# A change to a kernel

A Trainium2 kernel in Tile. Each change is traced through the code before it is run; then its result is given, and at the end why.

## The inputs

From the reference program:

~~~python
D_MODEL = 1024
BATCH = 1
SEQ = 512
DEPTH = 2
HEAD_DIM = 64
MIX_WIDTH = D_MODEL
FOX_HEADS = MIX_WIDTH // (4 * HEAD_DIM)
MOBA_HEADS = MIX_WIDTH // (4 * HEAD_DIM)
RWKV_HEADS = MIX_WIDTH // (2 * HEAD_DIM)
FOX_WIDTH = FOX_HEADS * HEAD_DIM
MOBA_WIDTH = MOBA_HEADS * HEAD_DIM
RWKV_WIDTH = RWKV_HEADS * HEAD_DIM
RWKV_DECAY_LORA = 64
RWKV_ICLR_LORA = 64
RWKV_GATE_LORA = 160
RWKV_GN_EPS = 64e-5
FOX_IN = 3 * FOX_WIDTH + FOX_HEADS
MOBA_IN = 3 * MOBA_WIDTH
RWKV_IN = 3 * RWKV_WIDTH + RWKV_DECAY_LORA + RWKV_ICLR_LORA + RWKV_GATE_LORA
IN_WIDTH = FOX_IN + MOBA_IN + RWKV_IN
FOX_QBLOCK = 128
MOBA_BLOCK = 256
MOBA_TOPK = 3
MOBA_QCHUNK = 32
ROPE_THETA = 500000.0
ROPE_DIM = HEAD_DIM // 4
FFN_DIM = 2816
MEM_LEN = 256
XATTN_HEADS = 4
XATTN_HEAD_DIM = 128
XATTN_WIDTH = XATTN_HEADS * XATTN_HEAD_DIM
NORM_EPS = 1e-6
kernel_name = 'hybrid_fox_rwkv7_moba_macaron'
~~~

The reference program's inputs, by name, type and shape:

~~~text
x: float32 [1, 512, 1024]
mem: float32 [1, 256, 1024]
positions: int32 [1, 512]
ffn1_norm: float32 [2, 1024]
ffn1_w_in: float32 [2, 1024, 5632]
ffn1_w_out: float32 [2, 2816, 1024]
mix_norm: float32 [2, 1024]
mix_w_in: float32 [2, 1024, 3364]
mix_w_out: float32 [2, 1024, 1024]
fox_f_bias: float32 [2, 4]
fox_q_gain: float32 [2, 64]
fox_k_gain: float32 [2, 64]
moba_q_gain: float32 [2, 64]
moba_k_gain: float32 [2, 64]
rwkv_mu: float32 [2, 1824]
rwkv_w0: float32 [2, 512]
rwkv_w2: float32 [2, 64, 512]
rwkv_a0: float32 [2, 512]
rwkv_a2: float32 [2, 64, 512]
rwkv_g2: float32 [2, 160, 512]
rwkv_k_k: float32 [2, 512]
rwkv_k_a: float32 [2, 512]
rwkv_r_k: float32 [2, 8, 64]
rwkv_ln_w: float32 [2, 512]
rwkv_ln_b: float32 [2, 512]
xattn_norm: float32 [2, 1024]
xattn_mem_norm: float32 [2, 1024]
xattn_w_q: float32 [2, 1024, 512]
xattn_w_kv: float32 [2, 1024, 1024]
xattn_q_gain: float32 [2, 128]
xattn_k_gain: float32 [2, 128]
xattn_w_out: float32 [2, 512, 1024]
ffn2_norm: float32 [2, 1024]
ffn2_w_in: float32 [2, 1024, 5632]
ffn2_w_out: float32 [2, 2816, 1024]
~~~

## The kernel

This version passes the check below. Parts that the changes do not touch are left out, as marked.

~~~python
import numpy as np
import concourse.bass as bass
from concourse import mybir
from concourse.masks import make_identity
F32 = mybir.dt.float32
F32R = mybir.dt.float32r
BF16 = mybir.dt.bfloat16
I32 = mybir.dt.int32
AF = mybir.ActivationFunctionType
ALU = mybir.AluOpType
AX = mybir.AxisListType
PSUM = bass.MemoryType.PSUM
P = 128
D = 1024
KC = D // P
# ... lines 16 to 23 stand in the diff
Z_LO = Z_R + 3 * 512
DECAY = float(np.exp(-0.5))
GN_EPS = 64e-5
INV_FREQ = [1.0, 0.1939227432012558, 0.03760603070259094, 0.007292664609849453, 0.0014142135623842478,
            0.00027424818836152554, 5.3182957344688475e-05, 1.0313385246263351e-05]
TWO_PI = 2 * np.pi
MAGIC = 1.5 * 2.0 ** 23
SAFE_PI = float(np.nextafter(np.float32(np.pi), np.float32(0)))
def _pi_parts():
# ... lines 33 to 36 left out
_INS = ['x', 'mem', 'positions', 'ffn1_norm', 'ffn1_w_in', 'ffn1_w_out', 'mix_norm', 'mix_w_in', 'mix_w_out',
        'fox_f_bias', 'fox_q_gain', 'fox_k_gain', 'moba_q_gain', 'moba_k_gain',
# ... lines 39 to 41 left out
H = (slice(0, 64), slice(64, 128))
def c3(ap):
    return ap.rearrange("p (c t) -> p c t", c=8)
def f32(ap):
    return ap.bitcast(F32)
class TagPool:
    def __init__(self, pool, bufs):
        self.pool, self.bufs = pool, bufs
    def tile(self, shape, dtype, name, tag):
        return self.pool.tile(shape, dtype, name=name, tag=tag, bufs=self.bufs.get(tag, 1))
class Trunk:
# ... lines 53 to 67 left out
    def split(self, v, gain=None):
# ... lines 69 to 74 left out
        nc.scalar.activation(hv, v, AF.Copy)
# ... lines 76 to 78 left out
        mm = self.nc.tensor.matmul
        mm(ps, lh, rh, start=start, stop=False)
        mm(ps, lh, rl, start=False, stop=False)
        mm(ps, ll, rh, start=False, stop=stop)
    def setup(self, const):
        nc, ins = self.nc, self.ins
        self.ident = const.tile([P, P], F32, name="ident")
# ... lines 86 to 88 left out
        rows = [('ffn1_norm', 8), ('mix_norm', 8), ('xattn_norm', 8), ('xattn_mem_norm', 8), ('ffn2_norm', 8),
# ... lines 90 to 99 left out
    def load_params(self, pool, pspool):
        nc, ins = self.nc, self.ins
        n = self.nparam
        for l in range(DEPTH):
            st = pool.tile([P, P], F32, name="pstage", tag="pstage")
# ... lines 105 to 120 left out
    def par(self, name, l, i=0):
        o = self.poff[name] + i
        return self.params[:, l, o:o + 1]
# ... lines 124 to 134 left out
        ps = pspool.tile([P, 512], F32, name="psx", tag="st")
# ... lines 136 to 143 left out
    def norm_chunk(self, m, pspool):
# ... lines 145 to 153 left out
        sq = pool.tile([P, S], F32, name="sq", tag="sq")
# ... lines 155 to 158 left out
        ps = pspool.tile([P, 512], F32, name="psx", tag="st")
# ... lines 160 to 173 left out
        self.nc.gpsimd.tensor_tensor(out, in_, self.mhalf.to_broadcast(list(in_.shape)), op=ALU.pow)
    def project_out(self, pspool, chunks, w, coef, after=None):
# ... lines 176 to 179 left out
            ps = pspool.tile([P, 512], F32, name="acc", tag="acc")
# ... lines 181 to 190 left out
        after = None
# ... lines 192 to 199 left out
                        ps = ap.tile([P, 512], F32, name="acc", tag="acc")
# ... lines 201 to 227 left out
        ps = pspool.tile([P, 512], F32, name="psx", tag="st")
# ... lines 229 to 234 left out
    def make_masks(self, const, tmp):
# ... lines 236 to 238 left out
        self.blk = const.tile([P, P], F32, name="blk")
# ... lines 240 to 245 left out
        self.gmask = const.tile([P, 2, 64], F32, name="gmask")
# ... lines 247 to 252 left out
        t1 = tmp.tile([P, 64], F32, name="lmask1", tag="lmask1", bufs=1)
        for h in range(4):
# ... lines 255 to 257 left out
            nc.gpsimd.affine_select(out=t1[r, c], in_=self.ones[r, :32], pattern=[[1, 32]], compare_op=ALU.is_ge,
                                    fill=0.0, base=-16, channel_multiplier=0)
            nc.gpsimd.affine_select(out=self.lmask[r, c], in_=t1[r, c], pattern=[[0, 32]], compare_op=ALU.is_ge,
                                    fill=0.0, base=15, channel_multiplier=-1)
        self.id64 = const.tile([P, 64], F32, name="id64")
# ... lines 263 to 287 left out
        d = self.dpar = const.tile([P, DEPTH, 13], F32, name="dpar")
# ... lines 289 to 295 left out
    def rope_tables(self, const, pool, pspool):
# ... lines 297 to 299 left out
        pf = pool.tile([NT, P], F32, name="posf", tag="posf")
        nc.vector.tensor_copy(pf, pi)
        ps = pspool.tile([P, 512], F32, name="psx", tag="st")
# ... lines 303 to 308 left out
        k = pool.tile([P, NT, 8], F32, name="kk", tag="kr")
        r = pool.tile([P, 2, NT, 8], F32, name="rr", tag="rr")
        nc.vector.tensor_scalar(k, ang, 1.0 / TWO_PI, MAGIC, op0=ALU.mult, op1=ALU.add)
        nc.vector.tensor_scalar(k, k, MAGIC, None, op0=ALU.subtract)
        src = ang
        for c in PI_PARTS:
            nc.vector.scalar_tensor_tensor(r[:, 0], k, -c, src, op0=ALU.mult, op1=ALU.add)
            src = r[:, 0]
        nc.vector.tensor_scalar(r[:, 1], r[:, 0], TWO_PI / 4, None, op0=ALU.add)
        nc.vector.tensor_scalar(k, r[:, 1], TWO_PI / 2, None, op0=ALU.is_gt)
        nc.vector.scalar_tensor_tensor(r[:, 1], k, -TWO_PI, r[:, 1], op0=ALU.mult, op1=ALU.add)
# ... lines 320 to 323 left out
        for i in range(2):
            c = slice(8 * i, 8 * i + 8)
            nc.vector.tensor_copy(self.sc[:, 0, :, c], sc[:, 1])
            nc.vector.tensor_scalar(self.sc[:, 1, :, c], sc[:, 0], 2.0 * i - 1, None, op0=ALU.mult)
    def zproj(self, pspool, wh, wl, m):
        ps = pspool.tile([P, 512], F32, name="acc", tag="acc")
# ... lines 330 to 332 left out
    def shift(self, ps, m, mu, out):
        nc = self.nc
        z = self.rw.tile([P, S + 1], F32, name="zt", tag="zt")
        nc.gpsimd.memset(z[:m, 0:1], 0.0)
        nc.vector.tensor_tensor(z[:m, 1:], ps[:m], self.rsb[:m], op=ALU.mult)
        nc.gpsimd.tensor_tensor(out, z[:m, 0:S], z[:m, 1:], op=ALU.subtract)
        nc.vector.scalar_tensor_tensor(out, out, mu, z[:m, 1:], op0=ALU.mult, op1=ALU.add)
    def rwkv_prep(self, l, ap, rp, at, ab):
        nc, rw = self.nc, self.rw
        w = self.ins['mix_w_in'][l]
        self.tw = rw.tile([P, S], F32, name="tw", tag="tw")
        ps = self.zproj(ap, *self.weights(w[:, Z_LO:Z_LO + P]), P)
        self.shift(ps, P, self.par('rwkv_mu', l, 12), self.tw)
        nc.scalar.activation(self.tw[0:64], self.tw[0:64], AF.Tanh)
        self.gs = []
        for i, m in ((0, P), (1, 32)):
            g = rw.tile([P, S], F32, name=f"gs{i}", tag=f"gs{i}")
            if i == 0:
                ps = self.zproj(ap, *self.weights(w[:, Z_LO + P:Z_LO + 256]), P)
            else:
                ps = self.zproj(ap, *self.weights(w[:, Z_LO + 256:Z_LO + 288], w[:, 768:772]), 36)
                self.fox_gates(l, ps, rp, at, ab)
            self.shift(ps, m, self.par('rwkv_mu', l, 13 + i)[:m], g[:m])
            nc.scalar.activation(g[:m], g[:m], AF.Tanh, scale=0.5)
            nc.vector.tensor_scalar(g[:m], g[:m], 0.5, 0.5, op0=ALU.mult, op1=ALU.add)
            self.gs.append(g)
    def fox_gates(self, l, ps, rp, at, ab):
        nc, rw = self.nc, self.rw
        fb = rw.tile([P, 1], F32, name="fb", tag="fb")
        with nc.allow_non_contiguous_dma(reason="four biases"):
            nc.scalar.dma_start(fb[32:36, :], self.ins['fox_f_bias'][l].unsqueeze(1))
# ... lines 364 to 370 stand in the diff
        nc.vector.tensor_copy(f, pf[:, :16])
        e = rw.tile([P, 16], F32, name="fe", tag="fe")
        nc.vector.scalar_tensor_tensor(e, f, -1.0, f, op0=ALU.mult, op1=ALU.min)
        nc.scalar.activation(e, e, AF.Exp)
        q = rw.tile([P, 16], F32, name="fq", tag="fq")
        nc.vector.tensor_scalar(q, e, 2.0, None, op0=ALU.add)
        nc.vector.reciprocal(q, q)
        nc.vector.tensor_tensor(e, e, q, op=ALU.mult)
        t2 = rw.tile([P, 16], F32, name="ft", tag="ft")
        nc.vector.tensor_tensor(t2, e, e, op=ALU.mult)
        nc.vector.tensor_scalar(q, t2, 1.0 / 15, None, op0=ALU.mult)
        for d in (13, 11, 9, 7, 5, 3):
            nc.vector.scalar_tensor_tensor(q, q, 1.0 / d, t2, op0=ALU.add, op1=ALU.mult)
# ... lines 384 to 390 stand in the diff
                                 start=u == 0, stop=u == t)
        cp = rw.tile([P, 3, 16], BF16, name="cp", tag="cp")
        nc.vector.tensor_copy(f, pc[:, :16])
        for i in range(3):
            nc.vector.tensor_copy(cp[:, i], f)
            if i < 2:
                nc.vector.tensor_tensor(f, f, cp[:, i], op=ALU.subtract)
        src = cp.rearrange("p i (t a h) -> p i t a h", t=NT, a=2)
        for dst, o, sg in ((self.cq, 0, 1.0), (self.ck, 3, -1.0)):
            pd = ab.tile([P, 2, 512], F32, name="sp", tag="sp")
            for a in range(2):
                tb = at.tile([P, NT, P], F32, name="p", tag="p" if a == 0 else "pT")
                nc.gpsimd.memset(tb, 1.0)
                for i in range(3):
                    nc.vector.tensor_scalar(tb.rearrange("p t (h c) -> p t h c", h=2)[:, :, :, o + i], src[:, i, :, a, :], sg, None,
                                            op0=ALU.mult)
                for t in range(NT):
                    nc.tensor.transpose(pd[:, a, t * P:(t + 1) * P], tb[:, t], self.ident)
            nc.vector.tensor_copy(dst, pd)
    def rwkv_z(self, l, hp, ap):
        w, rw = self.ins['mix_w_in'][l], self.rw
        krv = []
        for i, nm in ((1, "k"), (0, "r"), (2, "v")):
            c = Z_R + i * 512 + hp * P
            pz = self.zproj(ap, *self.weights(w[:, c:c + P]), P)
            out = rw.tile([P, S], F32, name="z" + nm, tag="z" + nm)
# ... lines 417 to 430 stand in the diff
        nc.scalar.dma_start(lw[0:64, :], self.ins['rwkv_w2'][l][:, ch])
        nc.scalar.dma_start(lw[64:128, :], self.ins['rwkv_a2'][l][:, ch])
# ... lines 433 to 448 stand in the diff
        Dt = rw.tile([P, 8, 65], F32, name="Dt", tag="Dt")
        nc.gpsimd.memset(Dt[:, :, 0:1], 1.0)
        nc.scalar.activation(Dt[:, :, 1:65], c3(L), AF.Exp)
        Di = rw.tile([P, S], F32, name="Di", tag="Di")
# ... lines 453 to 502 stand in the diff
        A = rw.tile([64, 16, 16], F32, name="A16", tag="A16")
        for q in range(4):
            d = slice(16 * q, 16 * q + 16)
            nc.sync.dma_start(A[d], scA.rearrange("h c s t -> (h c) s t")[:, d, d])
        I = rw.tile([64, 16, 16], F32, name="P16", tag="P16")
        tmp = rw.tile([64, 16, 16], F32, name="T16", tag="V2")
        nc.vector.tensor_copy(I, self.id16[0:64])
        for u in range(15, 0, -1):
            n = 16 - u
            nc.vector.tensor_tensor(tmp[:, 0:u, 0:n], A[:, 0:u, u:u + 1].to_broadcast([64, u, n]),
                                    I[:, u:u + 1, u:16].to_broadcast([64, u, n]), op=ALU.mult)
            nc.vector.tensor_tensor(I[:, 0:u, u:16], I[:, 0:u, u:16], tmp[:, 0:u, 0:n], op=ALU.subtract)
        for q in range(4):
            d = slice(16 * q, 16 * q + 16)
            nc.sync.dma_start(scP.rearrange("h c s t -> (h c) s t")[:, d, d], I[d])
        Pf = st["Pf"] = rw.tile([P, 8, 64], F32, name="Pf", tag="Pf")
# ... lines 519 to 543 stand in the diff
        for h in range(2):
            nc.gpsimd.tensor_tensor(A1[H[h]], G[H[h], h], self.lmask[H[h]].unsqueeze(1).to_broadcast([64, 8, 64]), op=ALU.mult)
        p0 = ps()
        for c in range(8):
            for h in range(2):
# ... lines 549 to 560 stand in the diff
                b0 = slice(64 * h, 64 * h + 32)
                mm(p3[b0, c, 0:32], Pf[b0, c, 0:32], V1[b0, c, 0:32], start=True, stop=True)
        p2 = ps()
        for c in range(8):
            for h in range(2):
                mm(p2[H[h], c, :], V1[H[h], c, :], Pf[H[h], c, :], start=True, stop=True)
        for h in range(2):
# ... lines 568 to 573 stand in the diff
            b0, b1 = slice(64 * h, 64 * h + 32), slice(64 * h + 32, 64 * h + 64)
# ... lines 575 to 651 stand in the diff
        nc.vector.tensor_scalar(var, var, 1.0 / 64, GN_EPS, op0=ALU.mult, op1=ALU.add)
        self.rsqrt(var, var)
        nc.vector.tensor_tensor(yc, yc, var.unsqueeze(2).to_broadcast([P, 8, 64]), op=ALU.mult)
        pyt = ps(1)[:, 0, :]
        for t in range(NT):
# ... lines 657 to 667 stand in the diff
            pss = [ap.tile([P, 512], F32, name="acc", tag="acc") for _ in range(2)]
            for t in range(NT):
                o = pss[t // 2][:, (t % 2) * 256:(t % 2) * 256 + 256]
                for i, (wh, wl) in enumerate(parts):
                    for kk in range(4):
                        k = 4 * i + kk
                        a, b = self.xh[:, k, t * P:(t + 1) * P], self.xl[:, k, t * P:(t + 1) * P]
                        mm = self.nc.tensor.matmul
                        mm(o, a, wh[:, kk, :], start=k == 0, stop=False)
                        mm(o, b, wh[:, kk, :], start=False, stop=False)
                        mm(o, a, wl[:, kk, :], start=False, stop=k == KC - 1)
            for t in range(NT):
                sink(t, pss[t // 2][:, (t % 2) * 256:(t % 2) * 256 + 256], u * 256, (u + 1) * 256)
    def values(self, l, col, ap, vt):
        def sink(t, ps, lo, hi):
            self.nc.scalar.activation(vt[:, t, :], ps, AF.Copy, scale=self.rs[:, t:t + 1])
        self.ztok(self.ins['mix_w_in'][l], col, (2,), ap, sink)
    def heads(self, w, col, u, ap, at, ab, dst, d, gain, pre=None):
        nc = self.nc
        n = NT * 256 // d
        q = at.tile([P, NT, 256], F32, name="p", tag="p")
        def sink(t, ps, lo, hi):
            nc.scalar.activation(q[:, t, :], ps, AF.Copy, scale=self.rs[:, t:t + 1])
        self.ztok(w, col, (u,), ap, sink)
        def finish():
            sq = at.tile([P, NT, 256], F32, name="pT", tag="pT")
            self.head_rms(at, q.rearrange("p t (h d) -> p (t h) d", d=d), sq.rearrange("p t (h d) -> p (t h) d", d=d), n, d)
            if pre is not None:
                pre(q, sq)
            ps = ab.tile([P, 2, 512], F32, name="sp", tag="sp")
            for a in range(2):
                for t in range(NT):
                    nc.tensor.transpose(ps[:, a, t * P:(t + 1) * P], q[:, t, a * P:(a + 1) * P], self.ident)
            if gain is None:
                nc.vector.tensor_copy(dst, ps)
            else:
                nc.scalar.activation(dst, ps, AF.Copy, scale=gain)
        return finish
    def head_rms(self, at, q3, sq3, n, d):
        nc = self.nc
        nc.gpsimd.tensor_tensor(sq3, q3, q3, op=ALU.mult)
        r = at.tile([P, 16], F32, name="hr", tag="hr")
        nc.vector.tensor_reduce(r[:, :n], sq3, axis=AX.X, op=ALU.add)
        nc.vector.tensor_scalar(r[:, :n], r[:, :n], 1.0 / d, EPS, op0=ALU.mult, op1=ALU.add)
        self.rsqrt(r[:, :n], r[:, :n])
        nc.vector.tensor_tensor(q3, q3, r[:, :n].unsqueeze(2).to_broadcast([P, n, d]), op=ALU.mult)
    def rope(self, l, i):
        nc = self.nc
        def pre(q, tmp):
            nc.vector.tensor_tensor(q.rearrange("p t (h d) -> p (t h) d", d=64), q.rearrange("p t (h d) -> p (t h) d", d=64),
                                    self.gm[:, i, :].unsqueeze(1).to_broadcast([P, 16, 64]), op=ALU.mult)
            x = q.rearrange("p t (h d) -> p t h d", d=64)[:, :, :, 0:16]
            m = tmp.rearrange("p t (i h d) -> p i t h d", i=4, d=16)
            c, s = (self.sc[:, j].unsqueeze(2).to_broadcast([P, NT, 4, 16]) for j in range(2))
            nc.vector.tensor_tensor(m[:, 0], x, c, op=ALU.mult)
            nc.vector.tensor_tensor(m[:, 1, :, :, 0:8], x[:, :, :, 8:16], s[:, :, :, 0:8], op=ALU.mult)
            nc.vector.tensor_tensor(m[:, 1, :, :, 8:16], x[:, :, :, 0:8], s[:, :, :, 8:16], op=ALU.mult)
            nc.vector.tensor_tensor(x, m[:, 0], m[:, 1], op=ALU.add)
        return pre
    def softmax_pt(self, at, bp, sp, n, scale=1.0):
# ... lines 728 to 732 left out
        sm = at.tile([P, 2], F32, name="sm", tag="sm")
# ... lines 734 to 737 left out
        pt = bp.tile([P, 2, 512], F32, name="sp", tag="sp")
# ... lines 739 to 747 left out
    def causal(self, at, bp, qT, kT, vt, t, pr, out, fox):
        nc = self.nc
        mm = nc.tensor.matmul
        n = (t + 1) * P
        tq = slice(t * P, n)
        sp = bp.tile([P, 2, 512], F32, name="sp", tag="sp")
        for h in range(2):
            mm(sp[:, h, :n], qT[H[h], pr, tq], kT[H[h], pr, :n], start=True, stop=False)
        if fox:
            for h in range(2):
                r = slice(64 * h, 64 * h + 6)
                mm(sp[:, h, :n], self.cq[r, pr, tq], self.ck[r, pr, :n], start=False, stop=False)
        for h in range(2):
            mm(sp[:, h, tq], self.identb, self.maskb, start=False, stop=True)
        pT = self.softmax_pt(at, bp, sp, n)
        po = bp.tile([P, 2, 512], F32, name="sp", tag="sp")[:, 0] if bp.bufs.get("po") is None else \
            bp.tile([P, 512], F32, name="po", tag="po")
        for h in range(2):
            c = slice((2 * pr + h) * 64, (2 * pr + h + 1) * 64)
            for j in range(t + 1):
                mm(po[H[h], :P], vt[:, j, c], pT[:, h, j, :], start=j == 0, stop=j == t)
        out(po[:, :P])
# ... lines 770 to 773 left out
    def mem_kv(self, l, kv, at, bp):
        nc = self.nc
        self.mkT = kv.tile([P, 4, 256], F32, name="mkT", tag="mkT")
        self.mv = kv.tile([P, 2, 512], F32, name="mv", tag="mv")
# ... lines 778 to 783 left out
        sq = mtk[:, 1, 0]
# ... lines 785 to 788 left out
        for k in range(0, KC, 2):
            ps = bp.tile([P, 512], F32, name="acc", tag="acc")
# ... lines 791 to 793 left out
            for i in range(2):
                g = self.par('xattn_mem_norm', l, k + i)
                src = ps[:, i * 256:(i + 1) * 256]
# ... lines 797 to 800 left out
        for u in range(4):
            ps = bp.tile([P, 512], F32, name="acc", tag="acc")
            parts = [self.weights(w[512 * i:512 * i + 512, u * 256:(u + 1) * 256]) for i in range(2)]
            for t in range(2):
                for i, (wh, wl) in enumerate(parts):
                    for kk in range(4):
                        k = 4 * i + kk
                        self.three(ps[:, t * 256:(t + 1) * 256], mh[:, k, t * P:(t + 1) * P], ml[:, k, t * P:(t + 1) * P],
                                   wh[:, kk, :], wl[:, kk, :], k == 0, k == KC - 1)
            dst = kt if u < 2 else self.mv
            for t in range(2):
                nc.scalar.activation(dst[:, t, (u % 2) * 256:(u % 2) * 256 + 256], ps[:, t * 256:(t + 1) * 256], AF.Copy,
                                     scale=ms[:, t:t + 1])
        for t in range(2):
            self.head_rms(at, kt[:, t, :].rearrange("p (h d) -> p h d", h=4),
                          mtk[:, 1, 1, t * 512:(t + 1) * 512].rearrange("p (h d) -> p h d", h=4), 4, P)
            ps = bp.tile([P, 512], F32, name="acc", tag="acc")
            for h in range(4):
                nc.tensor.transpose(ps[:, h * P:(h + 1) * P], kt[:, t, h * P:(h + 1) * P], self.ident)
            nc.vector.tensor_scalar(self.mkT[:, :, t * P:(t + 1) * P], ps.rearrange("p (h k) -> p h k", h=4),
                                    self.par('xattn_k_gain', l), None, op0=ALU.mult)
    def xattn(self, l, xp, bp):
        nc = self.nc
        mm = nc.tensor.matmul
        oh = xp.tile([P, 4, S], F32R, name="oh", tag="oh")
        ol = xp.tile([P, 4, S], F32R, name="ol", tag="ol")
        qTs, fin = [], []
        for u in range(2):
            qTs.append(xp.tile([P, 2, S], F32, name="xqT", tag="xqT"))
            fin.append(self.heads(self.ins['xattn_w_q'][l], 0, u, bp, xp, bp, qTs[u], P, self.par('xattn_q_gain', l)))
        for u in range(2):
            fin[u]()
            for t in range(NT):
                tq = slice(t * P, (t + 1) * P)
                sp = bp.tile([P, 2, 512], F32, name="sp", tag="sp")
                for i in range(2):
                    mm(sp[:, i, :256], qTs[u][:, i, tq], self.mkT[:, 2 * u + i, :], start=True, stop=True)
                pT = self.softmax_pt(xp, bp, sp, 256, scale=P ** -0.5)
                po = bp.tile([P, 512], F32, name="po", tag="po")
                for i in range(2):
                    h = 2 * u + i
                    for j in range(2):
                        mm(po[:, i * P:(i + 1) * P], self.mv[:, j, h * P:(h + 1) * P], pT[:, i, j, :], start=j == 0, stop=j == 1)
                src = po[:, :256].rearrange("p (h q) -> p h q", h=2)
                o = oh[:, 2 * u:2 * u + 2, tq]
                nc.scalar.activation(o, src, AF.Copy)
                nc.vector.tensor_tensor(ol[:, 2 * u:2 * u + 2, tq], src, f32(o), op=ALU.subtract)
        return oh, ol
    def mixer_and_xattn(self, l):
# ... lines 850 to 854 left out
        xt = self.xp.tile([P, KC, S], F32, name="qkT", tag="x")
        fq, fk, mq, mk = (xt[:, 2 * i:2 * i + 2, :] for i in range(4))
        with sb("raw") as raw:
            fv = raw.tile([P, NT, 256], F32, name="fv", tag="fv")
            mv = raw.tile([P, NT, 256], F32, name="mvv", tag="mvv")
            self.yr = raw.tile([P, 6, S], F32, name="yr", tag="yr")
            self.cq = raw.tile([P, 2, S], BF16, name="cq", tag="cq")
            self.ck = raw.tile([P, 2, S], BF16, name="ck", tag="ck")
            self.gm = raw.tile([P, 2, 64], F32, name="gm", tag="gm")
            for i, nm in enumerate(('moba_q_gain', 'moba_k_gain')):
# ... lines 865 to 916 stand in the diff
                with pp("bp") as bp_:
                    self.yh = yy.tile([P, KC, S], F32R, name="yh", tag="yh")
                    self.yl = yy.tile([P, KC, S], F32R, name="yl", tag="yl")
                    bp = TagPool(bp_, {"acc": 1, "po": 1, "sp": 3})
                    with sb("at") as at_:
                        at = TagPool(at_, {"p": 2, "pT": 2, "mx": 2, "sm": 2, "hr": 2})
                        def step(t, pr):
                            self.causal(at, bp, mq, mk, mv, t, pr,
                                        lambda ps: self.split_y(ps, 6 + pr, slice(t * P, (t + 1) * P)), False)
                        for k in range(6):
                            nc.scalar.activation(self.yh[:, k, :], self.yr[:, k, :], AF.Copy)
                            nc.gpsimd.tensor_tensor(self.yl[:, k, :], self.yr[:, k, :], f32(self.yh[:, k, :]), op=ALU.subtract)
                        for t in range(NT):
                            for pr in range(2):
                                step(t, pr)
                        self.mem_kv(l, kv, at, bp)
                with sb("sq") as sqp, pp("wo", 4) as ap, pp("wos", 2) as sp:
                    self.x = self.xp.tile([P, KC, S], F32, name="x", tag="x")
# ... lines 935 to 937 left out
                    self.project_out(ap, [(k, self.yh[:, k, :], self.yl[:, k, :]) for k in (2, 3, 4, 5, 0, 1, 6, 7)],
                                     self.ins['mix_w_out'][l], 1.0, lambda m: self.norm_chunk(m, sp))
                yy_.__exit__(None, None, None)
                with sb("xa") as xa_:
                    xp = TagPool(xa_, {"p": 3, "pT": 2, "mx": 2, "sm": 2, "hr": 2, "xqT": 2})
                    with pp("xb", 1) as xb_:
                        oh, ol = self.xattn(l, xp, TagPool(xb_, {"acc": 2, "po": 2, "sp": 2}))
                    with sb("sq") as sqp, pp("wo", 4) as ap, pp("wos", 2) as sp:
                        self.norm_begin('ffn2_norm', l, sqp)
                        self.project_out(ap, [(k, oh[:, k, :], ol[:, k, :]) for k in range(4)],
                                         self.ins['xattn_w_out'][l], 1.0, lambda m: self.norm_chunk(m, sp))
    def run(self):
        tc, nc = self.tc, self.nc
        with tc.tile_pool(name="const", bufs=1) as const, tc.tile_pool(name="xg", bufs=1) as self.xg, \
                tc.tile_pool(name="xs", bufs=1) as self.xp, \
                tc.tile_pool(name="small", bufs=1) as self.small, tc.tile_pool(name="w", bufs=1) as wp:
            self.wpool = TagPool(wp, {"wraw": 3, "whi": 3, "wlo": 3})
            self.setup(const)
            self.x = self.xp.tile([P, KC, S], F32, name="x", tag="x")
            self.scx = self.tc.dram_tile([KC, P, S], F32, name="scx")
# ... lines 958 to 993 left out
~~~

## The check

Each version is built for the chip and then run in the instruction-level simulator with its race detector on. The run must end, and the outputs must be finite and agree with the reference within bounds. A version can fail by a data race, a semaphore race, a deadlock, NaN or inf, wrong values, a read of memory that it has not written, or a refusal by the build. The simulator fills memory that was never written with NaN and refuses most reads of bytes that still belong to an earlier tile. Tile gives a tile its slot at its first write; tiles of one tag take their slots in the order in which the code first writes them, while other ready work may be reordered; a deadlock over slots is found when the kernel is built. The race detector takes semaphore waits and drains, with what follows from them, as order. Queue order serves between TensorE's matmuls and transposes, except in the row-tile case below; on another engine it does not order a compute instruction's write after an earlier compute instruction's read, whatever the distance. It also counts as data races, when nothing orders them, two engines on one PSUM bank and 32-partition quadrant, reads included; two matmuls from different row tiles of one tiling mode into one bank and quadrant; and two Pool instructions in which different Q7 cores both read or both write the same 16 partitions, the cores being counted from each operand's start partition. A wait on an engine's compute instruction covers its earlier compute instructions. Most reads of SBUF or PSUM bytes last written under another tensor's name are refused, padding included.

## Change 1, to the kernel above

~~~diff
--- before.py
+++ after.py
@@ -16,8 +16,9 @@
 S = 512
 NT = S // P
 DEPTH = 2
-RW = {"e": 3, "tk1": 2, "tk2": 3, "zv": 2, "Pf": 2, "DC": 2}
-RP = {"acc": 2, "el": 1, "t1": 1, "t2": 2, "sp": 1}
+CHAIN, STEPS = 3000, 1500
+RW = {"e": 3, "tk1": 2, "tk2": 3, "zr": 2, "Pf": 2, "DC": 2, "N": 2}
+RP = {"acc": 2, "t": 4, "sp": 1}
 FF = 2816
 EPS = 1e-6
 Z_R = 772 + 768
@@ -364,7 +365,7 @@
         fz = rw.tile([P, S], F32, name="fz", tag="e")
         nc.vector.tensor_tensor(fz[32:36], ps[32:36], self.rsb[32:36], op=ALU.mult)
         nc.vector.tensor_scalar(fz[32:36], fz[32:36], fb[32:36], None, op0=ALU.add)
-        pf = rp.tile([P, 512], F32, name="t1", tag="t1")
+        pf = self.bank(1)[:, 0]
         for t in range(NT):
             nc.tensor.transpose(pf[:, t * 4:t * 4 + 4], fz[32:36, t * P:(t + 1) * P], self.ident[32:36, 32:36])
         f = rw.tile([P, 16], F32, name="f", tag="f")
@@ -384,7 +385,7 @@
         nc.vector.scalar_tensor_tensor(q, q, 1.0, e, op0=ALU.add, op1=ALU.mult)
         nc.vector.tensor_scalar(f, f, 0.0, None, op0=ALU.min)
         nc.vector.scalar_tensor_tensor(f, q, -2.0, f, op0=ALU.mult, op1=ALU.add)
-        pc = rp.tile([P, 512], F32, name="t1", tag="t1")
+        pc = self.bank(1)[:, 0]
         for t in range(NT):
             for u in range(t + 1):
                 nc.tensor.matmul(pc[:, t * 4:t * 4 + 4], self.upper if u == t else self.ones, f[:, u * 4:u * 4 + 4],
@@ -417,14 +418,13 @@
             self.shift(pz, P, self.par('rwkv_mu', l, 4 * i + hp), out)
             krv.append(out)
         return krv
-    def rwkv_scaled(self, l, hp, krv, rp):
-        nc, rw = self.nc, self.rw
+    def bank(self, c=8):
+        return self.tp.tile([P, 512], F32, name="t", tag="t").rearrange("p (c t) -> p c t", c=c)
+    def rwkv_scaled(self, l, hp, st):
+        nc, rw, ps = self.nc, self.rw, self.bank
         mm, tr = nc.tensor.matmul, nc.tensor.transpose
         ch = slice(hp * P, hp * P + P)
-        k, r, v = krv
-        st = {"v": v}
-        def ps():
-            return rp.tile([P, 512], F32, name="el", tag="el")
+        k, r, v = st["krv"]
         def e():
             return rw.tile([P, S], F32, name="e", tag="e")
         lw = rw.tile([P, P], F32, name="lw", tag="lw")
@@ -433,16 +433,23 @@
         kkg = self.par('rwkv_k_k', l, hp)
         sq = e()
         nc.scalar.activation(sq, k, AF.Square, scale=kkg)
-        pn = ps()
+        pn = ps(1)
         for t in range(NT):
-            mm(pn[:, 2 * t:2 * t + 2], sq[:, t * P:(t + 1) * P], self.blk[:, 63:65], start=True, stop=True)
+            mm(pn[:, 0, 2 * t:2 * t + 2], sq[:, t * P:(t + 1) * P], self.blk[:, 63:65], start=True, stop=True)
         rn = rw.tile([P, 8], F32, name="rn", tag="rn")
-        nc.vector.tensor_scalar(rn, pn[:, :8], 1e-24, None, op0=ALU.max)
+        nc.vector.tensor_scalar(rn, pn[:, 0, :8], 1e-24, None, op0=ALU.max)
         self.rsqrt(rn, rn)
-        pw = ps()
+        yield
+        pw = ps(1)[:, 0]
         mm(pw, lw[0:64, :], self.tw[0:64, :], start=True, stop=True)
         ld = e()
         nc.scalar.activation(ld, pw, AF.Tanh, scale=0.5, bias=self.dpar[:, l, hp:hp + 1])
+        yield
+        pa = ps(1)[:, 0]
+        mm(pa, lw[64:128, :], self.tw[64:128, :], start=True, stop=True)
+        a = rw.tile([P, S], F32, name="a", tag="a")
+        nc.scalar.activation(a, pa, AF.Tanh, scale=0.5, bias=self.dpar[:, l, 4 + hp:5 + hp])
+        yield
         nc.vector.tensor_scalar(ld, ld, -0.5 * DECAY, -0.5 * DECAY, op0=ALU.mult, op1=ALU.add)
         L = e()
         nc.vector.tensor_tensor_scan(L, self.cmask, ld, 0.0, op0=ALU.mult, op1=ALU.add)
@@ -453,50 +460,50 @@
         nc.scalar.activation(Di, L, AF.Exp, scale=-1.0)
         DC = st["DC"] = rw.tile([P, 8, 1], F32, name="DC", tag="DC")
         nc.vector.tensor_copy(DC, Dt[:, :, 64:65])
-        pa = ps()
-        mm(pa, lw[64:128, :], self.tw[64:128, :], start=True, stop=True)
-        a = rw.tile([P, S], F32, name="a", tag="a")
-        nc.scalar.activation(a, pa, AF.Tanh, scale=0.5, bias=self.dpar[:, l, 4 + hp:5 + hp])
         nc.vector.tensor_scalar(a, a, 0.5, 0.5, op0=ALU.mult, op1=ALU.add)
         rx = e().rearrange("p (g d) -> p g d", g=8)
         nc.vector.tensor_copy(rx, rn.unsqueeze(2).to_broadcast([P, 8, 64]))
-        pb = ps()
+        pb = ps(1)[:, 0]
         for t in range(NT):
             tr(pb[:, t * P:(t + 1) * P], rx[:, 2 * t:2 * t + 2, :].rearrange("p a b -> p (a b)"), self.ident)
         kk = e()
         nc.vector.scalar_tensor_tensor(kk, k, kkg, pb, op0=ALU.mult, op1=ALU.mult)
+        yield
         u = e()
         nc.vector.tensor_scalar(u, a, self.par('rwkv_k_a', l, hp), self.dpar[:, l, 8 + hp:9 + hp], op0=ALU.mult, op1=ALU.add)
         nc.gpsimd.tensor_tensor(k, k, u, op=ALU.mult)
         nc.vector.tensor_tensor(a, a, kk, op=ALU.mult)
         b = a
-        E = st["E"] = rw.tile([P, 8, 2, 64], F32, name="E", tag="E")
+        ER = st["ER"] = rw.tile([P, 8, 2, 64], F32, name="ER", tag="ER")
         B = st["B"] = rw.tile([P, 8, 2, 64], F32, name="B", tag="B")
-        for h in range(2):
-            nc.vector.tensor_tensor(E[H[h], :, h, :], c3(kk[H[h]]), Dt[H[h], :, 0:64], op=ALU.mult)
+        nc.vector.tensor_tensor(ER[:, :, 0, :], c3(kk), Dt[:, :, 0:64], op=ALU.mult)
+        for h in range(2):
             nc.vector.tensor_tensor(B[H[h], :, h, :], c3(b[H[h]]), c3(Di[H[h]]), op=ALU.mult)
             nc.vector.tensor_tensor(B[H[h], :, 1 - h, :], c3(k[H[h]]), c3(Di[H[h]]), op=ALU.mult)
-        for h in range(2):
-            nc.scalar.activation(E[H[h], :, 1 - h, :], c3(v[H[h]]), AF.Copy)
-        R = st["R"] = rw.tile([P, 8, 64], F32, name="R", tag="R")
-        nc.vector.tensor_tensor(R, c3(r), Dt[:, :, 1:65], op=ALU.mult)
+        nc.vector.tensor_tensor(ER[:, :, 1, :], c3(r), Dt[:, :, 1:65], op=ALU.mult)
         nc.vector.scalar_tensor_tensor(r, r, self.par('rwkv_r_k', l, hp), k, op0=ALU.mult, op1=ALU.mult)
-        pbn = ps()
+        pbn = ps(1)[:, 0]
         mm(pbn, self.blk, r, start=True, stop=True)
-        nc.vector.tensor_tensor(v, v, pbn, op=ALU.mult)
-        return st
-    def rwkv_inverse(self, l, hp, st, rp):
-        nc, rw = self.nc, self.rw
-        mm, tr = nc.tensor.matmul, nc.tensor.transpose
-        E, B, R, DC = st["E"], st["B"], st["R"], st["DC"]
-        def ps(c=8):
-            return rp.tile([P, 512], F32, name="t1", tag="t1").rearrange("p (c t) -> p c t", c=c)
+        nc.vector.tensor_tensor(r, v, pbn, op=ALU.mult)
+        st["bv"] = r
+        yield
+    def rwkv_gram(self, l, hp, st):
+        nc, rw, ps = self.nc, self.rw, self.bank
+        mm = nc.tensor.matmul
+        ER, B = st["ER"], st["B"]
         G = st["G"] = rw.tile([P, 2, 8, 64], F32, name="G", tag="G")
-        for h in range(2):
-            pg = ps()
-            for c in range(8):
-                mm(pg[:, c, :], B[H[h], c].rearrange("p a b -> p (a b)"), E[H[h], c, h, :], start=True, stop=True)
-            nc.vector.tensor_tensor(G[:, h], pg, self.gmask[:, 0:1, :].to_broadcast([P, 8, 64]), op=ALU.mult)
+        N = st["N"] = rw.tile([P, 2, 8, 64], F32, name="N", tag="N")
+        for q in range(2):
+            pg = [ps(4).rearrange("p c (i t) -> p c i t", i=2) for _ in range(2)]
+            for c in range(4):
+                for h in range(2):
+                    mm(pg[h][:, c].rearrange("p i t -> p (i t)"), B[H[h], 4 * q + c].rearrange("p a b -> p (a b)"),
+                       ER[H[h], 4 * q + c].rearrange("p a b -> p (a b)"), start=True, stop=True)
+            for i, dst in ((0, G), (1, N)):
+                for h in range(2):
+                    nc.vector.tensor_tensor(dst[:, h, 4 * q:4 * q + 4, :], pg[h][:, :, i],
+                                            self.gmask[:, i:i + 1, :].to_broadcast([P, 4, 64]), op=ALU.mult)
+            yield
         scA, scP = self.scA[hp % 2], self.scP[hp % 2]
         for h in range(2):
             nc.sync.dma_start(scA[h].rearrange("c s t -> s c t"), G[H[h], h])
@@ -519,25 +526,44 @@
         for h in range(2):
             nc.sync.dma_start(Pf[H[h]], scP[h].rearrange("c s t -> s c t"))
         yield
-        N = st["N"] = rw.tile([P, 2, 8, 64], F32, name="N", tag="N")
-        for h in range(2):
-            pg = ps()
-            for c in range(8):
-                mm(pg[:, c, :], B[H[h], c].rearrange("p a b -> p (a b)"), R[H[h], c, :], start=True, stop=True)
-            nc.vector.tensor_tensor(N[:, h], pg, self.gmask[:, 1:2, :].to_broadcast([P, 8, 64]), op=ALU.mult)
-        B2 = B.rearrange("p c a b -> p c (a b)")
-        nc.gpsimd.tensor_tensor(B2, B2, DC.to_broadcast([P, 8, P]), op=ALU.mult)
-        BT = st["BT"] = rw.tile([P, 8, P], F32, name="BT", tag="BT")
-        self.rwkv_rows(BT, B, ps)
-        KV = st["KV"] = rw.tile([P, 8, P], F32, name="KV", tag="KV")
-        self.rwkv_rows(KV, E, ps)
+    def rwkv_rows(self, l, hp, st):
+        nc, rw, ps = self.nc, self.rw, self.bank
+        mm, tr = nc.tensor.matmul, nc.tensor.transpose
+        ER, B, G, v = st["ER"], st["B"], st["G"], st["krv"][2]
+        KX = st["KX"] = rw.tile([P, 8, 2, 64], F32, name="KX", tag="KX")
+        KV = st["KV"] = rw.tile([P, 8, 2, 64], F32, name="KV", tag="KV")
+        pk = ps()
+        for c in range(8):
+            for h in range(2):
+                mm(pk[H[h], c, :], ER[H[h], c, 0, :], self.id64[H[h]], start=True, stop=True)
+        nc.scalar.activation(KX[:, :, 0, :], pk, AF.Copy)
+        yield
+        pv = ps()
+        for c in range(8):
+            for h in range(2):
+                mm(pv[H[1 - h], c, :], v[H[h], c * 64:c * 64 + 64], self.id64[H[h]], start=True, stop=True)
+        for h in range(2):
+            nc.scalar.activation(KV[H[1 - h], :, h, :], pv[H[1 - h]], AF.Copy)
+        yield
         px = ps()
         for c in range(8):
             for h in range(2):
-                o = H[1 - h]
-                mm(px[H[h], c, :], G[o, h, c, :], KV[o, c, H[h]], start=True, stop=True)
-        X = st["X"] = rw.tile([P, 8, 64], F32, name="X", tag="X")
-        nc.scalar.activation(X, px, AF.Copy)
+                mm(px[H[h], c, :], G[H[1 - h], h, c, :], KV[H[1 - h], c, h, :], start=True, stop=True)
+        nc.scalar.activation(KX[:, :, 1, :], px, AF.Copy)
+        yield
+        B2 = B.rearrange("p c a b -> p c (a b)")
+        nc.gpsimd.tensor_tensor(B2, B2, st["DC"].to_broadcast([P, 8, P]), op=ALU.mult)
+        BT = st["BT"] = rw.tile([P, 8, P], F32, name="BT", tag="BT")
+        for q in range(2):
+            pk = ps(4)
+            for c in range(4):
+                tr(pk[:, c, :], B2[:, 4 * q + c], self.ident)
+            nc.scalar.activation(BT[:, 4 * q:4 * q + 4], pk, AF.Copy)
+            yield
+    def rwkv_inverse(self, l, hp, st):
+        nc, rw, ps = self.nc, self.rw, self.bank
+        mm = nc.tensor.matmul
+        G, Pf = st["G"], st["Pf"]
         def tk():
             return rw.tile([P, 8, 64], F32, name="tk1", tag="tk1")
         A1 = tk()
@@ -549,12 +575,14 @@
                 mm(p0[H[h], c, :], Pf[H[h], c, :], self.id64[H[h]], start=True, stop=True)
         Tf = tk()
         nc.scalar.activation(Tf, p0, AF.Copy)
+        yield
         p1 = ps()
         for c in range(8):
             for h in range(2):
                 mm(p1[H[h], c, :], A1[H[h], c, :], Tf[H[h], c, :], start=True, stop=True)
         V1 = tk()
         nc.scalar.activation(V1, p1, AF.Copy)
+        yield
         p3 = ps()
         for c in range(8):
             for h in range(2):
@@ -568,6 +596,7 @@
             b0 = slice(64 * h, 64 * h + 32)
             nc.vector.tensor_tensor(Tf[b0, :, 0:32], Tf[b0, :, 0:32], p3[b0, :, 0:32], op=ALU.subtract)
         nc.vector.tensor_tensor(Pf, Pf, p2, op=ALU.subtract)
+        yield
         p4 = ps(16)
         V2 = rw.tile([P, 8, 32], F32, name="V2", tag="V2")
         for h in range(2):
@@ -575,77 +604,79 @@
             for c in range(8):
                 mm(p4[b1, c, :], G[b0, h, c, 32:64], Tf[b0, c, 0:32], start=True, stop=True)
             nc.scalar.activation(V2[b1], p4[b1, 0:8], AF.Copy)
+        yield
         p5 = ps(16)
         for h in range(2):
             b0, b1 = slice(64 * h, 64 * h + 32), slice(64 * h + 32, 64 * h + 64)
             for c in range(8):
                 mm(p5[b0, c, :], V2[b1, c, :], Pf[b1, c, 32:64], start=True, stop=True)
             nc.scalar.activation(Pf[b0, :, 32:64], p5[b0, 0:8], AF.Copy, scale=-1.0)
-    def rwkv_rows(self, dst, src, ps):
+        yield
+    def rwkv_transitions(self, l, hp, st):
+        nc, rw, ps = self.nc, self.rw, self.bank
+        mm = nc.tensor.matmul
+        DC, N, BT, KX, KV, Pf = (st[n] for n in ("DC", "N", "BT", "KX", "KV", "Pf"))
+        def tk():
+            return rw.tile([P, 8, 64], F32, name="tk2", tag="tk2")
+        Ac = st["Ac"] = tk()
+        nc.gpsimd.tensor_tensor(Ac, self.id64.unsqueeze(1).to_broadcast([P, 8, 64]), DC.to_broadcast([P, 8, 64]), op=ALU.mult)
+        W1 = tk()
         for q in range(2):
-            pk = ps(4)
+            pw = ps(4)
+            c4 = slice(4 * q, 4 * q + 4)
             for c in range(4):
-                self.nc.tensor.transpose(pk[:, c, :], src[:, 4 * q + c].rearrange("p a b -> p (a b)"), self.ident)
-            self.nc.scalar.activation(dst[:, 4 * q:4 * q + 4], pk, AF.Copy)
-    def rwkv_states(self, l, hp, st, rp):
-        nc, rw = self.nc, self.rw
+                for h in range(2):
+                    mm(pw[H[h], c, :], Pf[H[h], 4 * q + c, :], KX[H[h], 4 * q + c].rearrange("p a b -> p (a b)"), start=True, stop=True)
+            nc.vector.tensor_copy(W1[:, c4, :], pw[:, :, 0:64])
+            for h in range(2):
+                nc.scalar.activation(KV[H[h], c4, h, :], pw[H[h], :, 64:128], AF.Copy, scale=-1.0)
+            yield
+        pA = ps()
+        for c in range(8):
+            for h in range(2):
+                mm(pA[H[h], c, :], W1[H[h], c, :], BT[H[h], c, H[h]], start=True, stop=True)
+        nc.vector.tensor_tensor(Ac, Ac, pA, op=ALU.subtract)
+        yield
+        pR = ps()
+        for c in range(8):
+            for h in range(2):
+                mm(pR[H[h], c, :], W1[H[h], c, :], N[H[h], h, c, :], start=True, stop=True)
+        Rc = st["Rc"] = tk()
+        nc.vector.tensor_tensor(Rc, st["ER"][:, :, 1, :], pR, op=ALU.subtract)
+        yield
+    def rwkv_states(self, l, hp, st):
+        nc, rw, ps = self.nc, self.rw, self.bank
         mm, tr = nc.tensor.matmul, nc.tensor.transpose
-        R, DC, N, BT, KV, X, Pf, bv = (st[n] for n in ("R", "DC", "N", "BT", "KV", "X", "Pf", "v"))
+        N, BT, KV, Ac, Rc = (st[n] for n in ("N", "BT", "KV", "Ac", "Rc"))
         ch = slice(hp * P, hp * P + P)
+        def tk():
+            return rw.tile([P, 8, 64], F32, name="tk2", tag="tk2")
         g2 = rw.tile([P, 2, P], F32, name="g2", tag="g2")
         nc.sync.dma_start(g2[:, 0, :], self.ins['rwkv_g2'][l][0:P, ch])
         nc.sync.dma_start(g2[0:32, 1, :], self.ins['rwkv_g2'][l][P:160, ch])
-        def ps(c=8):
-            return rp.tile([P, 512], F32, name="t2", tag="t2").rearrange("p (c t) -> p c t", c=c)
-        def tk():
-            return rw.tile([P, 8, 64], F32, name="tk2", tag="tk2")
-        pw1 = ps()
-        for c in range(8):
-            for h in range(2):
-                mm(pw1[H[h], c, :], Pf[H[h], c, :], KV[H[h], c, H[h]], start=True, stop=True)
-        W1 = tk()
-        nc.scalar.activation(W1, pw1, AF.Copy)
-        pw2 = ps()
-        for c in range(8):
-            for h in range(2):
-                mm(pw2[H[h], c, :], Pf[H[h], c, :], X[H[h], c, :], start=True, stop=True)
-        for h in range(2):
-            nc.scalar.activation(KV[H[h], :, H[h]], pw2[H[h]], AF.Copy, scale=-1.0)
-        Ac = tk()
-        nc.gpsimd.tensor_tensor(Ac, self.id64.unsqueeze(1).to_broadcast([P, 8, 64]), DC.to_broadcast([P, 8, 64]), op=ALU.mult)
-        pA = ps()
-        for c in range(8):
-            for h in range(2):
-                mm(pA[H[h], c, :], W1[H[h], c, :], BT[H[h], c, H[h]], start=True, stop=True)
-        nc.vector.tensor_tensor(Ac, Ac, pA, op=ALU.subtract)
-        pR = ps()
-        for c in range(8):
-            for h in range(2):
-                mm(pR[H[h], c, :], W1[H[h], c, :], N[H[h], h, c, :], start=True, stop=True)
-        Rc = tk()
-        nc.vector.tensor_tensor(Rc, R, pR, op=ALU.subtract)
         St = tk()
         pS = ps()
         for c in range(7):
             for h in range(2):
-                mm(pS[H[h], c, :], BT[:, c, H[h]], KV[:, c, H[h]], start=True, stop=c == 0)
+                mm(pS[H[h], c, :], BT[:, c, H[h]], KV[:, c, h, :], start=True, stop=c == 0)
             if c:
                 for h in range(2):
                     mm(pS[H[h], c, :], Ac[H[h], c, :], St[H[h], c, :], start=False, stop=True)
             nc.vector.tensor_copy(St[:, c + 1, :], pS[:, c, :])
-        yc, y2 = tk(), tk()
-        sm = rw.tile([P, 2, 2, NT], F32, name="sm", tag="sm")
-        yc5 = yc.rearrange("p (t h) d -> p h t d", h=2)
-        for h in range(2):
-            pY = ps()
-            for c in range(8):
-                o = pY[H[c % 2], c // 2, :]
-                mm(o, N[:, h, c, :], KV[:, c, H[h]], start=True, stop=c == 0)
+        pY = ps().rearrange("p (h t) d -> p h t d", h=2)
+        for c in range(8):
+            for h in range(2):
+                o = pY[H[c % 2], h, c // 2, :]
+                mm(o, N[:, h, c, :], KV[:, c, h, :], start=True, stop=c == 0)
                 if c:
                     mm(o, Rc[H[h], c, :], St[H[h], c, :], start=False, stop=True)
-            nc.vector.tensor_reduce(sm[:, 0, h], pY[:, 0:NT], axis=AX.X, op=ALU.add)
-            nc.vector.tensor_scalar(sm[:, 0, h], sm[:, 0, h], 1.0 / 64, None, op0=ALU.mult)
-            nc.vector.tensor_tensor(yc5[:, h], pY[:, 0:NT], sm[:, 0, h].unsqueeze(2).to_broadcast([P, NT, 64]), op=ALU.subtract)
+        yc, y2 = tk(), tk()
+        sm = rw.tile([P, 2, NT], F32, name="sm", tag="sm")
+        nc.vector.tensor_reduce(sm, pY, axis=AX.X, op=ALU.add)
+        nc.vector.tensor_scalar(sm, sm, 1.0 / 64, None, op0=ALU.mult)
+        nc.vector.tensor_tensor(yc.rearrange("p (t h) d -> p h t d", h=2), pY,
+                                sm.unsqueeze(3).to_broadcast([P, 2, NT, 64]), op=ALU.subtract)
+        yield
         nc.scalar.activation(y2, yc, AF.Square)
         var = rw.tile([P, 8], F32, name="var", tag="var")
         nc.vector.tensor_reduce(var, y2, axis=AX.X, op=ALU.add)
@@ -657,11 +688,13 @@
             tr(pyt[:, t * P:(t + 1) * P], yc[:, 2 * t:2 * t + 2, :].rearrange("p a b -> p (a b)"), self.ident)
         out = self.yr[:, 2 + hp, :]
         nc.scalar.activation(out, pyt, AF.Identity, scale=self.par('rwkv_ln_w', l, hp), bias=self.par('rwkv_ln_b', l, hp))
-        nc.gpsimd.tensor_tensor(out, out, bv, op=ALU.add)
+        nc.gpsimd.tensor_tensor(out, out, st["bv"], op=ALU.add)
+        yield
         pgt = ps(1)[:, 0, :]
         mm(pgt, g2[:, 0, :], self.gs[0], start=True, stop=False)
         mm(pgt, g2[0:32, 1, :], self.gs[1][0:32], start=False, stop=True)
         nc.vector.tensor_tensor(out, out, pgt, op=ALU.mult)
+        yield
     def ztok(self, w, col, us, ap, sink):
         for u in us:
             parts = [self.weights(w[512 * i:512 * i + 512, col + u * 256:col + (u + 1) * 256]) for i in range(2)]
@@ -865,52 +898,54 @@
                 nc.scalar.dma_start(self.gm[:, i, :], self.ins[nm][l].unsqueeze(0).to_broadcast([P, 64]))
             nc.vector.tensor_scalar(self.gm[:, 0, :], self.gm[:, 0, :], 0.125, None, op0=ALU.mult)
             with sb("rw") as rw_, pp("rp", 1) as rp_:
-                rp = TagPool(rp_, RP)
+                rp = self.tp = TagPool(rp_, RP)
                 self.rw = at = TagPool(rw_, RW)
                 w = self.ins['mix_w_in'][l]
-                st, inv = {}, {}
-                def scaled(hp, z=None):
-                    st[hp] = self.rwkv_scaled(l, hp, z or self.rwkv_z(l, hp, rp), rp)
-                    inv[hp] = self.rwkv_inverse(l, hp, st[hp], rp)
-                    next(inv[hp])
-                def rest(hp):
-                    for _ in inv[hp]:
-                        pass
+                sts = [{} for _ in range(4)]
+                def z(hp):
+                    sts[hp]["krv"] = self.rwkv_z(l, hp, rp)
+                def go(*parts):
+                    gens = [f(l, hp, sts[hp]) for f, hp in parts]
+                    with tc.high_priority(offset=CHAIN):
+                        while gens:
+                            gens = [g for g in gens if next(g, gens) is not gens]
                 def fox(t, pr):
-                    self.causal(at, rp, fq, fk, fv, t, pr,
-                                lambda ps: nc.scalar.activation(self.yr[:, pr, t * P:(t + 1) * P], ps, AF.Copy), True)
-                z0 = self.rwkv_z(l, 0, rp)
+                    with tc.high_priority(offset=STEPS):
+                        self.causal(at, rp, fq, fk, fv, t, pr,
+                                    lambda ps: nc.scalar.activation(self.yr[:, pr, t * P:(t + 1) * P], ps, AF.Copy), True)
+                def unit(*a):
+                    f = self.heads(*a)
+                    with tc.high_priority(offset=STEPS):
+                        f()
+                scaled, gram, rows = self.rwkv_scaled, self.rwkv_gram, self.rwkv_rows
+                inverse, trans, states = self.rwkv_inverse, self.rwkv_transitions, self.rwkv_states
+                z(0)
                 self.rwkv_prep(l, rp, rp, at, rp)
-                scaled(0, z0)
-                f0 = self.heads(w, 0, 0, rp, at, rp, fq, 64, self.dpar[:, l, 12:13])
-                rest(0)
-                f0()
-                scaled(1)
-                f0 = self.heads(w, 0, 1, rp, at, rp, fk, 64, self.par('fox_k_gain', l))
-                self.rwkv_states(l, 0, st[0], rp)
-                f0()
-                self.values(l, 0, rp, fv)
-                rest(1)
-                scaled(2)
-                fox(0, 0)
-                self.rwkv_states(l, 1, st[1], rp)
-                fox(0, 1)
-                fox(1, 0)
-                f0 = self.heads(w, 772, 0, rp, at, rp, mq, 64, None, self.rope(l, 0))
-                rest(2)
-                f0()
-                scaled(3)
-                fox(1, 1)
-                fox(2, 0)
-                self.rwkv_states(l, 2, st[2], rp)
-                f0 = self.heads(w, 772, 1, rp, at, rp, mk, 64, None, self.rope(l, 1))
-                rest(3)
-                f0()
-                self.values(l, 772, rp, mv)
-                fox(2, 1)
-                self.rwkv_states(l, 3, st[3], rp)
-                fox(3, 0)
-                fox(3, 1)
+                fill = [[lambda: unit(w, 0, 0, rp, at, rp, fq, 64, self.dpar[:, l, 12:13]),
+                         lambda: unit(w, 0, 1, rp, at, rp, fk, 64, self.par('fox_k_gain', l)),
+                         lambda: self.values(l, 0, rp, fv)],
+                        [lambda: fox(0, 0), lambda: fox(0, 1), lambda: unit(w, 772, 0, rp, at, rp, mq, 64, None, self.rope(l, 0))],
+                        [lambda: fox(1, 0), lambda: fox(1, 1), lambda: fox(2, 0), lambda: unit(w, 772, 1, rp, at, rp, mk, 64, None, self.rope(l, 1))],
+                        [lambda: self.values(l, 772, rp, mv), lambda: fox(2, 1), lambda: fox(3, 0), lambda: fox(3, 1)]]
+                go((scaled, 0))
+                go((gram, 0))
+                for hp in range(4):
+                    n = hp + 1
+                    f = fill[hp]
+                    go((rows, hp))
+                    if n < 4:
+                        z(n)
+                    for g in f[:1]:
+                        g()
+                    go((inverse, hp), *([(scaled, n)] if 0 else []))
+                    for g in f[1:2]:
+                        g()
+                    go((trans, hp), *([(scaled, n)] if n < 4 else []))
+                    for g in f[2:3]:
+                        g()
+                    go((states, hp), *([(gram, n)] if n < 4 else []))
+                    for g in f[3:]:
+                        g()
             with sb("kv") as kv:
                 yy_ = sb("yy")
                 yy = yy_.__enter__()
~~~

### Trace

1. Hunks in order.
- Constants: `zv` 2→1 slot, `zr` 1→2, `N` 1→2. PSUM tags `el`, `t1`, `t2` merge into `t` with 4 slots.
- `fox_gates`: `pf` and `pc` come from `bank`.
- `rwkv_scaled`: becomes a generator and `pa` moves up. `E` and `R` become `ER`; the bonus goes into `r` (`st["bv"]`).
- `rwkv_gram`: `G` and `N` come from one matmul, with two `pg` banks per `q`.
- `rwkv_rows`: new `KX`, a 4-D `KV`, banks `pk`, `pv`, `px`; `BT` moves here.
- `rwkv_inverse`: yields only.
- `rwkv_transitions`: bank `pw`, `W1`, `KV`, `Ac`, `Rc`.
- `rwkv_states`: one `pY` for both heads; `sm` is [P,2,NT].
- Driver: `go` interleaves generators under `tc.high_priority`. No hand-written semaphore changes.

2. Space. PSUM before: acc 2 + el 1 + t1 1 + t2 2 + sp (2 banks) = 8. After: 2 + 4 + 2 = 8, the whole of PSUM. SBUF per partition: `E`→`ER` 0, `R` −2 KiB, `X` −2, `KX` +4, `N` +4, `zr` +2, `zv` −2, net +4 KiB. The total cannot be formed from the printed lines. The binding of `tc` in the mixer lies in lines 850 to 854, left out.

3. Does the interleaving deadlock on a single-slot tag?
- `ER`(hp) is last read by `Rc, st["ER"][:, :, 1, :], pR`. In `go((trans, hp), (scaled, n))`, trans runs q0, q1, pA, pR in rounds 1 to 4. Scaled runs rn, ld, a, kk, and writes `ER` in round 5. The read is traced first.
- `zv`(hp) is last read by `pv` in rows(hp), and `z(n)` follows it. `zk` and `B` end in scaled and rows.
- `G`(hp) ends at `p4` in inverse(hp), ahead of gram(n). `KX` ends in trans(hp). `KV` and `BT` end in states(hp), ahead of rows(n).
- Tag `V2` alternates gram's `tmp` and inverse's `V2`, each finished before the next.
None of these waits on later work.

4. Multi-slot tags.
- `zr`: r(0) lives to states(0) and r(1) takes slot two. `z(2)` is traced after states(0), so a slot is free.
- `N` and `Pf`: hp and n are live together in `go(states, gram)`, and each has two slots. `DC`(hp) ends at `Ac`.
- `tk2` (3): Ac, W1, Rc fill it. `St` takes W1's slot after `pR`. `yc` takes Ac's after `pS`. `y2` follows once `pY` has read Rc and St.
- `tk1` (2): V1 is written after `p1` has read A1.
- `e` (3): sq ends at `pn`, ld at the scan, L at `Di`, so rx, kk and u each find a slot.
- `t` (4): the fullest round is pS, pY, pg[0], pg[1], and each is drained before its `yield`.
No slot cycle shows at hp = 0, 1 or 3.

5. Who writes the new names before the first read?
- `KV[H[1-h], :, h, :]` is written in rows from `pv[H[1-h]]`, and `px` reads exactly that half.
- `KV[H[h], c4, h, :]` is written in trans for q = 0, 1. So `KV[:, c, h, :]` is complete on 128 partitions for `pS` and `pY`.
- `KX[:, :, 0]` comes from `pk` and `KX[:, :, 1]` from `px`, both on all partitions.
- `St[:, 0]` is never read, because of `if c:`. `St[:, 7]` is written at c = 6.
- `fq`, `fk`, `fv` are all in `fill[0]`, ahead of `fox(0, 0)`.
Every read has a writer under its own name.

6. Values.
- `pg[h][:, c]` = Bᵀ·[kk·D | r·D]. Index i = 0 goes to `G` with gmask 0 and i = 1 to `N` with gmask 1, matching the removed blocks. `B` is scaled by `DC` only afterwards, in rows.
- `pv[H[1-h], c]` = v[H[h], chunk c]ᵀ, equal to the removed transpose of `E[H[h], :, 1-h]`.
- `pw` columns 0:64 are the old `pw1` and 64:128 the old `pw2`, negated into `KV`.
- `r = v * pbn` is written after the matmul reads `r`, a dependency Tile tracks.
- In `pY` each group is a start matmul, followed at once by its accumulate where c > 0. A later start clears only the bits of finished groups; the Trainium skill, PSUM page, says such a start clears bits and leaves data.
The arithmetic agrees with the old version.

7. Two engines on one bank. In trans, VectorE reads `pw[:, :, 0:64]` and ScalarE reads `pw[H[h], :, 64:128]`: same bank, same quadrants. Both are accesses to one tile, and Tile serializes a same-bank pair of two engines within a tensor. That closes it. The `pS` copies against later matmuls are closed by the same tracking. The Pool instructions on `B2` and `Ac` have all operands starting at partition 0 and in SBUF, so the cores line up between these two and the operands are legal.

8. Row tiles into one bank and quadrant, new matmul by new matmul.
- gram: operands at `H[h]`, output on all 128 partitions, but `pg[0]` and `pg[1]` are separate live tiles, hence separate banks.
- `pk`, `pw`, `pA`, `pR`: row tile h writes `H[h]`, so quadrants 0–1 against 2–3.
- `pv`: row h writes `H[1-h]`. `px`: row 1−h writes `H[h]`. The quadrants are disjoint in both.
- `pw` and `pa` in scaled use rows 0:64 and 64:128 on all partitions, as separate tiles. ScalarE reads `pw` before the slot is released, so a reuse by `pa` goes through a wait.

9. `pY`. The removed code had `pY = ps()` inside `for h`, one tile per head. Now `pY = ps().rearrange("p (h t) d -> p h t d", h=2)` is one bank, with `o = pY[H[c % 2], h, c // 2, :]`. The output partitions depend on c, not on h.
- c = 0: only the 128-row matmuls run.
- c = 1, h = 0: a 128-row matmul, then `mm(o, Rc[0:64], St[0:64])`: row tile 0, 64×64, partitions 64–127, columns 0:64.
- c = 1, h = 1: a 128-row matmul, then `Rc[64:128]`: row tile 64, 64×64, partitions 64–127, columns 256:320.
- c = 4: partitions 0–63, columns 128:192 and 384:448.
- c = 7: partitions 64–127, columns 192:256 and 448:512.
Each pair is two row tiles of one tiling mode writing the same bank and quadrants. Does a wait order them? Their inputs `St[:, c]`, `Rc`, `N` and `KV` come from other engines and do not depend on the first matmul of the pair. No engine reads `pY` until `tensor_reduce(sm, pY, ...)` after the loop. Tile gives two TensorE instructions queue order only. The Trainium skill, PSUM page, says different row tiles cannot use one bank at the same time, software must synchronise them, and disjoint addresses in a bank and quadrant do not prevent a collision. A 128-row matmul sits between the two, but it is neither a semaphore wait nor a drain, which are what the check takes as order across row tiles. The pair is unordered.

10. Weighing. No slot deadlock, unwritten read or wrong value follows from the printed lines. A build refusal over the 4 KiB of growth or over `tc` is possible but cannot be shown. The `pY` conflict follows from the addressing itself, first at layer 0, hp = 0, c = 1. The one way out is a detector that lets the intervening 128-row matmul order the pair. The forecast is a data race on the `pY` bank.

Verdict before the run: it fails with a data race (chance of passing: 20 in 100).

### Result

The version failed with a data race.

~~~text
PsumBankConflict: PSUM bank conflict (core 0): PE WRITE(t_4041) and the earlier PE WRITE(t_4041) both use PSUM bank 4, partitions 64-95, and nothing orders them: the earlier instruction is PE instruction #2414 and engine PE is only synchronized with PE instructions through #2403. PSUM collision: two Tensor Engine matmuls from different row tiles (stationary operands at SBUF partitions 0 and 64, tiling mode 64x64) write the same PSUM bank quadrant (partitions 64-127 and 64-127) without ordering. The PE array runs different row tiles of one tiling mode concurrently; on trn2 this is NRT error 1004 (PSUM_COLLISION) at 4 or more fp32 columns per matmul and silently wrong sums at 1-2 columns.
Prior Instruction I-4045 :  PE Matmult out=[dt.float32@t_4041_set+32768:[[512, 64], [1, 64]]] in=[dt.float32@tk2_4006_set+64:[[512, 64], [1, 64]], dt.float32@tk2_3851_set+64:[[512, 64], [1, 64]]] start_tensor_calc=False stop_tensor_calc=True tile_size=(64, 64) tile_position=(0, 64) 
Current Instruction I-4047 :  PE Matmult out=[dt.float32@t_4041_set+33024:[[512, 64], [1, 64]]] in=[dt.float32@tk2_4006_set+32832:[[512, 64], [1, 64]], dt.float32@tk2_3851_set+32832:[[512, 64], [1, 64]]] start_tensor_calc=False stop_tensor_calc=True tile_size=(64, 64) tile_position=(64, 64) 
~~~

## Trying a fix

Step 9 found this: PE I-4045 and I-4047 are the `Rc` matmuls at c = 1 for h = 0 and 1, row tiles 0 and 64, in `pY` (`t_4041`, bank 4), unordered. A bank per head separates them without a wait; the mean and subtraction then follow per head.

~~~diff
--- before.py
+++ after.py
@@ -664,8 +664,8 @@
                     mm(pS[H[h], c, :], Ac[H[h], c, :], St[H[h], c, :], start=False, stop=True)
             nc.vector.tensor_copy(St[:, c + 1, :], pS[:, c, :])
-        pY = ps().rearrange("p (h t) d -> p h t d", h=2)
+        pY = [ps() for _ in range(2)]
         for c in range(8):
             for h in range(2):
-                o = pY[H[c % 2], h, c // 2, :]
+                o = pY[h][H[c % 2], c // 2, :]
                 mm(o, N[:, h, c, :], KV[:, c, h, :], start=True, stop=c == 0)
                 if c:
@@ -673,8 +673,10 @@
         yc, y2 = tk(), tk()
         sm = rw.tile([P, 2, NT], F32, name="sm", tag="sm")
-        nc.vector.tensor_reduce(sm, pY, axis=AX.X, op=ALU.add)
+        for h in range(2):
+            nc.vector.tensor_reduce(sm[:, h], pY[h][:, 0:NT], axis=AX.X, op=ALU.add)
         nc.vector.tensor_scalar(sm, sm, 1.0 / 64, None, op0=ALU.mult)
-        nc.vector.tensor_tensor(yc.rearrange("p (t h) d -> p h t d", h=2), pY,
-                                sm.unsqueeze(3).to_broadcast([P, 2, NT, 64]), op=ALU.subtract)
+        yc5 = yc.rearrange("p (t h) d -> p h t d", h=2)
+        for h in range(2):
+            nc.vector.tensor_tensor(yc5[:, h], pY[h][:, 0:NT], sm[:, h].unsqueeze(2).to_broadcast([P, NT, 64]), op=ALU.subtract)
         yield
         nc.scalar.activation(y2, yc, AF.Square)
~~~

Each `pY` bank now receives accumulates from one row tile only, so the reported pair cannot share a bank. The states and gram round asks for five `t` tiles over four slots, but `pS` is drained by work traced before `pg[1]`, so no slot cycle follows. PSUM stays at eight banks. Only columns 0:256 are read, and all are written. The remaining risk is a later fault that the early stop hid. Chance of passing: 84 in 100.

The patched version passed the check.

The run confirms that separate `pY` tiles per head remove the collision, that five `t` tiles fit four slots in the states and gram round, and that no later fault was hidden; the patched version was not run on a chip. The patch cures the fault. It gives up the shared `pY` bank, with its single reduction and single subtraction for both heads; the interleaving stays.

## Why change 1 failed

The rule is in the message and in the Trainium skill, PSUM page: row tiles of one tiling mode must not write one bank and quadrant without synchronisation. Before the change, `pY = ps()` inside `for h` gave each head its own tile, which protected the same matmuls. Message and page both give error 1004 for such a collision at 4 or more columns; these matmuls write 64. Whether the 128-row matmul in between keeps the pair apart on a chip was not run.

The trace in hindsight. Step 9 decided it, with the right cause.

Step 4 is false in one place: "`N` and `Pf`: hp and n are live together in `go(states, gram)`". `Pf`(hp) is last read by the `pw` matmuls in `rwkv_transitions`, and `rwkv_states` does not read it; only `N` overlaps there.

Step 1 says too little with "`rwkv_inverse`: yields only": the diff also moves its first part to `rwkv_gram` and `rwkv_rows`, and its banks now come from `bank`, where they came from tag `t1`. Steps 3 to 8 go by the new code, so nothing there turns on this.

Step 2 left the SBUF total and the binding of `tc` to left-out lines; the kernel built, which settles both. Step 10's doubt is settled for the detector: the 128-row matmul does not order the pair. The message does not name the layer or `hp`; layer 0, hp = 0 is likely. The trace named no second fault, and the patched version passed without showing one.

To carry over. When a change merges per-head PSUM tiles into one bank, list for each matmul its operand start partition (the row tile) and its output quadrants. Two row tiles of one tiling mode that reach the same quadrant need separate live tiles, or a wait or an explicit drain between them, even at disjoint columns.
